# Two-layer block: feed-forward, DFT convolution, memory attention and causal attention

A Trainium2 kernel in Tile, and a series of changes to it. Each change is traced through the code, then its result is given.

The kernel streams its weights through `wp` as `raw` chunks and splits each half chunk into a rounded high part `wh` on the scalar engine and a remainder `wl` on the vector engine, so that F32R matmuls rebuild near-fp32 products. `make` puts split halves into `state["made"]` ahead of use, and `half_chunk` pops them for the feed-forward, column, memory and output matmuls. Products collect in PSUM tiles of 512 fp32 columns under the tags "mm", "sc" and "aux", and `both_halves` adds the left and right 256 columns. Memory attention of layer 0 runs as two generators, `pairs[0]` and `pairs[1]`, which `go` advances between column matmuls. Data dependencies are tracked per tile access in traced order, and `in_order` adds issue-order edges for the engines named in `state["order"]`.

## The inputs

The reference program's inputs, by name, type and shape:

~~~text
x: float32 [1, 256, 1024]
mem: float32 [1, 256, 1024]
positions: int32 [1, 256]
ffn1_norm_g: float32 [2, 1024]
ffn1_w_gate: float32 [2, 1024, 2816]
ffn1_w_up: float32 [2, 1024, 2816]
ffn1_w_down: float32 [2, 2816, 1024]
mix_norm_g: float32 [2, 1024]
mem_norm_g: float32 [2, 1024]
w_mem_kv: float32 [2, 1024, 512]
mem_q_norm_g: float32 [2, 64]
mem_k_norm_g: float32 [2, 64]
w_o: float32 [2, 1024, 1024]
ffn2_norm_g: float32 [2, 1024]
ffn2_w_gate: float32 [2, 1024, 2816]
ffn2_w_up: float32 [2, 1024, 2816]
ffn2_w_down: float32 [2, 2816, 1024]
a_w_in: float32 [1, 1024, 1792]
a_dw_kernel: float32 [1, 31, 1, 768]
a_dw_bias: float32 [1, 768]
a_ln_g: float32 [1, 768]
a_ln_b: float32 [1, 768]
kv_norm_g: float32 [1024]
w_kv: float32 [1024, 1536]
k_norm_g: float32 [64]
b_w_in: float32 [1, 1024, 1024]
b_q_norm_g: float32 [1, 64]
~~~

## The kernel

This version passes the check below. Parts that the changes do not touch are left out, as marked.

~~~python
from contextlib import ExitStack
import numpy as np
import concourse.bass as bass
import concourse.tile as tile
from concourse import mybir
from concourse._compat import with_exitstack
F32 = mybir.dt.float32
F32R = mybir.dt.float32r
BF16 = mybir.dt.bfloat16
I32 = mybir.dt.int32
AF = mybir.ActivationFunctionType
ALU = mybir.AluOpType
AX = mybir.AxisListType
P = 128
DM = 1024
KD = DM // P
SEQ = 256
NT = SEQ // P
DFF = 2816
KF = DFF // P
HD = 64
MEM_HEADS = 4
MW = MEM_HEADS * HD
PW = DM - MW
BH = PW // HD
NPAIR = BH // 2
CC = PW // P
TAPS = 31
PAD = TAPS - 1
ROT = 16
HALF = ROT // 2
EPS = 1e-6
SCALE = HD ** -0.5
CH = 2048
HC = 1024
NB = 2 * MW
WARM = 10
MASKED = 1e30
GROUP = 512
REST = PW - GROUP
FREQS = P // 2
BLOCK = P - PAD
BLOCKS = (SEQ + BLOCK - 1) // BLOCK
WINDOWS = ((0, 0), (0, 1), (1, 1), (1, 2))
D_SPEC = 0
D_FWD = HC
D_INV = D_FWD + len(WINDOWS) * P
ND = D_INV + BLOCK
TERMS = 3 * 32
MEM_AT = 9
# ... lines 51 to 67 left out
AHEAD = 3
POOL_NORM = (1,)
OUT_KS = (6, 7, 0, 1, 2, 3, 4, 5)
INV_FREQ = [float.fromhex(h) for h in (
    "0x1.0000000000000p+0", "0x1.8d27600000000p-3", "0x1.3411900000000p-5", "0x1.ddee9e0000000p-8",
    "0x1.72ba420000000p-10", "0x1.1f91f00000000p-12", "0x1.be21880000000p-15", "0x1.5a0f4e0000000p-17")]
TWO_PI = 6.283185307179586
# ... lines 75 to 77 left out
ROUND = 12582912.0
V_FFN1, V_MIX, V_MEM, V_FFN2, V_KV = 0, 16, 32, 48, 64
V_CB = 72
V_LG = V_CB + CC
V_LB = V_LG + CC
V_QG = V_LB + CC
NV = V_QG + 2
G_MQ, G_MK, G_K, G_Q = 0, 1, 3, 4
NG = 5
C_ID, C_MASK, C_FREQ = 0, P, 2 * P
NCONST = 2 * P + HALF
@with_exitstack
def tile_kernel(ctx: ExitStack, tc: tile.TileContext, w, xT, memT, pos, vec, hg, const, spec, out):
    nc = tc.nc
    cp = ctx.enter_context(tc.tile_pool(name="cp", bufs=1))
    wp = ctx.enter_context(tc.tile_pool(name="wp", bufs=3))
    yp = ctx.enter_context(tc.tile_pool(name="yp", bufs=2))
    tp = ctx.enter_context(tc.tile_pool(name="tp", bufs=2))
    ps = ctx.enter_context(tc.tile_pool(name="ps", bufs=2, space=bass.MemoryType.PSUM))
    cst = cp.tile([P, NCONST], F32, name="cst")
    vt = cp.tile([P, NV], F32, name="vt")
    gt = cp.tile([P, NG * HD], F32, name="gt")
    pt = cp.tile([P, NT], I32, name="pt")
    x = cp.tile([P, KD, SEQ], F32, name="x")
    mT = cp.tile([P, KD, SEQ], F32, name="mT", tag="t8k")
    ident = cst[:, C_ID:C_ID + P]
    busy = cp.tile([P, 512], BF16, name="busy")
    nc.vector.memset(busy, 1.0)
    pw = ps.tile([P, 512], F32, name="pw", tag="sc", bufs=2)
    for i in range(WARM):
        nc.tensor.matmul(pw, busy[:, :P], busy, start=True, stop=True)
    onec = cp.tile([P, 1], F32, name="onec")
    nc.vector.memset(onec, 1.0 / DM)
    warm = cp.tile([P, 1], F32, name="warm")
    nc.scalar.dma_start(vt[:, :V_CB], vec[:, :V_CB])
    raw0 = wp.tile([P, CH], F32, name="raw0", tag="raw", bufs=3)
    q = HC // 2
    for tiles, cols in ((slice(0, 1), slice(0, q)), (slice(1, 2), slice(q, HC)), (slice(2, 4), slice(HC, CH)),
                        (slice(4, KD), None)):
        nc.sync.dma_start(x[:, tiles], xT[:, tiles])
        if cols is not None:
            nc.sync.dma_start(raw0[:, cols], w[0][:, cols])
    nc.scalar.activation(warm, onec, AF.Silu)
    onel = cp.tile([P, 1], F32, name="onel")
    nc.vector.memset(onel, 1.0 / PW)
    onem = cp.tile([P, P], F32, name="onem")
    nc.vector.memset(onem, 1.0 / PW)
    mhalf = cp.tile([P, 16], F32, name="mhalf")
    nc.vector.memset(mhalf, -0.5)
    state = {"chunk": 0, "half": 0, "raw": None, "order": "", "last": {}, "between": None, "made": []}
    class Ordered:
        def __init__(self, engine, key):
            self.engine, self.key = engine, key
        def __getattr__(self, name):
            f = getattr(self.engine, name)
            def call(*a, **k):
                i = f(*a, **k)
                return in_order(self.key, i) if self.key in state["order"] else i
            return call
    dve, act, gps = Ordered(nc.vector, "V"), Ordered(nc.scalar, "A"), Ordered(nc.gpsimd, "G")
    def A(i):
        return in_order("A", i)
    def V(i):
        return in_order("V", i)
    def behind(i, other):
        tc.add_manual_dep(i.ins, other.ins.name,
                          mybir.DependencyInfo(mybir.DependencyClass.NoSync, mybir.DependencyReason.DATA),
                          reason="issue order")
    def in_order(engine, i):
        last = state["last"].get(engine)
        if engine in state["order"] and last is not None and last is not i:
            behind(i, last)
        state["last"][engine] = i
        return i
    def tables(func):
        behind(nc.scalar.activation(warm, onec, func), state["func"])
    def mmul(*a, **k):
        return in_order("P", nc.tensor.matmul(*a, **k))
    def transp(*a, **k):
        i = in_order("P", nc.tensor.transpose(*a, **k))
        if state["between"] is not None:
            behind(i, state["between"])
            state["between"] = i
    def load_chunk(n):
        if n == 0:
            return raw0
        raw = wp.tile([P, CH], F32, name=f"raw{n}", tag="raw", bufs=3)
# ... lines 165 to 170 left out
    def half_hi():
# ... lines 172 to 175 left out
        wh = wp.tile([P, HC], F32R, name=f"wh{n}_{h}", tag="wh", bufs=4)
        wl = wp.tile([P, HC], F32R, name=f"wl{n}_{h}", tag="wl", bufs=4)
# ... lines 178 to 180 left out
        def hi(s):
            state["act"] = act.activation(wh[:, s], raw[:, s], AF.Copy)
            return state["act"]
        def lo(s):
            state["dve"] = dve.tensor_tensor(wl[:, s], raw[:, s], wh[:, s].bitcast(F32), op=ALU.subtract)
            return state["dve"]
        return wh, wl, parts, hi, lo
    def make(n):
        for _ in range(n):
            wh, wl, parts, hi, lo = half_hi()
            for s in parts:
                hi(s)
                lo(s)
            state["made"].append((wh, wl))
    def half_chunk():
        if not state["made"]:
            make(1)
        return state["made"].pop(0)
    def tiles_of(n_half):
        for n in range(n_half):
            wh, wl = half_chunk()
            for i in range(8):
                yield wh[:, i * P:(i + 1) * P], wl[:, i * P:(i + 1) * P]
    def mm3(o, wt, y, k, first, last, **kw):
        h, l = wt
        i = mmul(o, h, y[:, k, 0], start=first, stop=False, **kw)
        mmul(o, h, y[:, k, 1], start=False, stop=False, **kw)
        mmul(o, l, y[:, k, 0], start=False, stop=last, **kw)
        return i
    def mm_hi(o, wt, y, k, first):
        return mmul(o, wt[0], y[:, k].rearrange("p a s -> p (a s)"), start=first, stop=False)
    def mm_lo(o, wt, y, k, last):
        return mmul(o[:, :SEQ], wt[1], y[:, k, 0], start=False, stop=last)
    def mm2(o, wt, y, k, first, last):
        mm_hi(o, wt, y, k, first)
        mm_lo(o, wt, y, k, last)
    def mm_run(o, run, y, first, last, turns={}):
        i = None
        for k, wt in run:
            before, i = i, mm_hi(o, wt, y, k, k == first)
            if turns.get(k) is not None:
                state["between"] = i
                turns[k]()
                i, state["between"] = state["between"], None
            elif before is not None:
                behind(i, before)
        for k, wt in run:
            before, i = i, mm_lo(o, wt, y, k, k == last)
            behind(i, before)
    def mm_group2(o, y, turns):
        mm_run(o, list(enumerate(tiles_of(1))), y, 0, KD - 1, turns)
    def both_halves(name, o, tag):
        c = tp.tile([P, SEQ], F32, name=name + "c", tag="cvq")
        act.activation(c, o[:, SEQ:], AF.Copy)
        a = tp.tile([P, SEQ], F32, name=name, tag=tag)
        dve.tensor_tensor(a, o[:, :SEQ], c, op=ALU.add)
        return a
    def mm3_tok(o, wh, wl, y, t, k, c, first, last):
        s = slice(t * P, (t + 1) * P)
        mmul(o, y[:, k, 0, s], wh[:, c], start=first, stop=False)
        mmul(o, y[:, k, 0, s], wl[:, c], start=False, stop=False)
        mmul(o, y[:, k, 1, s], wh[:, c], start=False, stop=last)
    def psum(name, tag="mm", bufs=4):
        return ps.tile([P, 512], F32, name=name, tag=tag, bufs=bufs)
    def y_tiles(name):
        return yp.tile([P, KD, 2, SEQ], F32R, name=name, tag="y")
    def scaled_split(y, src, k, g, on_dve=False):
# ... lines 248 to 250 left out
        else:
            h = act.activation(yh[:, k], src, AF.Copy, scale=vt[:, g + k:g + k + 1])
        return h, dve.scalar_tensor_tensor(yl[:, k], src, vt[:, g + k:g + k + 1], yh[:, k].bitcast(F32),
                                                 op0=ALU.mult, op1=ALU.subtract)
    def square_sum(name, acc, src, first, adder=gps):
        if first:
            act.activation(acc, src, AF.Square)
        else:
            sq = tp.tile([P, SEQ], F32, name=name, tag="sq")
            act.activation(sq, src, AF.Square)
            adder.tensor_tensor(acc, acc, sq, op=ALU.add)
    def mean_cols(name, acc):
# ... lines 263 to 265 left out
        v = tp.tile([P, NT], F32, name=name + "v", tag="rv")
# ... lines 267 to 269 left out
    def rstd_cols(name, acc):
        v = mean_cols(name, acc)
        r = tp.tile([P, NT], F32, name=name, tag="rc", bufs=3)
        gps.tensor_tensor(r, v, mhalf[:, :NT], op=ALU.pow)
        return r
    def query_eps(name, v):
        e = cp.tile([P, NT], F32, name=name, tag="qe")
        dve.tensor_scalar(e, v, HD * EPS, None, op0=ALU.mult)
        return e
    def bcast_rows(name, r):
# ... lines 280 to 283 left out
        rb = tp.tile([P, SEQ], F32, name=name, tag="rb")
        dve.tensor_copy(rb, pb[:, :SEQ])
        return rb
    def new_acc(name):
        return tp.tile([P, SEQ], F32, name=name, tag="acc")
    def ffn(name, y, acc, nexts, store=False, quick=False, hook=None, after=None, hook_down=None, r=None, plan=None):
        plan = plan or {}
        rows_at = [j for (j, _, _), what in plan.items() if what == "rows"]
        hs = cp.tile([P, KF, 2, SEQ], F32R, name=name + "hs", tag="hs")
# ... lines 293 to 296 left out
        def mean():
            norm["r"] = rstd_cols(name + "nr", acc)
        def rows():
            norm["rb"] = bcast_rows(name + "nb", norm["r"])
        def planned(j, which):
            return {k: {"mean": mean, "rows": rows}.get(what, what) for (jj, w_, k), what in plan.items()
                    if (jj, w_) == (j, which)}
        def gated(j, g, h, rb):
            dve.tensor_tensor(g, g, rb, op=ALU.mult)
            s = tp.tile([P, SEQ], F32, name=f"{name}s{j}", tag="s")
# ... lines 307 to 312 left out
        for j in range(KF):
# ... lines 314 to 317 left out
            if first and j == 0:
                four = [psum(f"{name}{'gu'[i % 2]}{i // 2}") for i in range(4)]
                it = tiles_of(4)
                for k in range(KD):
                    for o in four:
                        mm2(o, next(it), y, k, k == 0, k == KD - 1)
                acc = new_acc(name + "acc0")
                behind(nc.scalar.dma_start(cst, const), state["act"])
                sq = cp.tile([P, KD, SEQ], F32, name="sq0", tag="kv")
                for k in range(KD):
                    act.activation(sq[:, k], x[:, k], AF.Square)
                n = KD
                while n > 1:
# ... lines 331 to 334 left out
                    if n == KD // 2:
                        behind(add, state["dve"])
            if first and j < 2:
                pg, pu = four[2 * j:2 * j + 2]
            else:
                at = ("sc", 2) if first and j == 2 else ()
                pg, pu = psum(f"{name}g{j}", *at), psum(f"{name}u{j}", *at)
                if j == 0:
                    wts = [list(tiles_of(1)) for _ in range(2)]
                    for ks in (range(KD - 1), (KD - 1,)):
                        for o, wt in zip((pg, pu), wts):
                            mm_run(o, [(k, wt[k]) for k in ks], y, 0, KD - 1)
                elif j == 1:
                    for o in (pg, pu):
                        for k, wt in enumerate(tiles_of(1)):
                            mm2(o, wt, y, k, k == 0, k == KD - 1)
                else:
                    mm_group2(pg, y, planned(j, "g"))
                    mm_group2(pu, y, planned(j, "u"))
            if j == 0 and "mean" not in plan.values() and r is None:
                mean()
            if rb is None and j < rows_at[0]:
                halves[j] = pg, pu
                if j < 2:
                    halves[j] = both_halves(f"{name}gs{j}", pg, "g"), both_halves(f"{name}h{j}", pu, "h")
                continue
            if rb is None:
                rb = norm["rb"]
            halves[j] = pg, pu
            for i in sorted(halves):
                g, h = halves.pop(i)
                if i > 1 or not rows_at:
                    g, h = both_halves(f"{name}gs{i}", g, "g"), (lambda i=i, h=h: both_halves(f"{name}h{i}", h, "h"))
                gated(i, g, h, rb)
# ... lines 369 to 371 left out
        acc = new_acc(name + "acc")
        it = tiles_of(KD * KF // 8)
        for m in range(KD):
            po = psum(f"{name}o{m}")
            if hook_down:
                with tc.issue_after(state["act"].ins):
                    hook_down(m)
            both_sums = m < KD - 1
            runs = []
            for k in range(KF):
                if both_sums:
                    if k == 0 or (m * KF + k) % 8 == 0:
                        runs.append([])
                    runs[-1].append((k, next(it)))
                else:
                    mm3(po[:, :SEQ], next(it), hs, k, k == 0, k == KF - 1)
            for run in runs:
                mm_run(po, run, hs, 0, KF - 1)
            if both_sums:
                d = both_halves(f"{name}d{m}", po, "g")
                dve.scalar_tensor_tensor(d, d, 0.5, rb, op0=ALU.mult, op1=ALU.mult)
            else:
                d = tp.tile([P, SEQ], F32, name=f"{name}d{m}", tag="g")
                dve.scalar_tensor_tensor(d, po[:, :SEQ], 0.5, rb, op0=ALU.mult, op1=ALU.mult)
            dve.tensor_tensor(x[:, m], d, x[:, m], op=ALU.add)
            if store:
                nc.sync.dma_start(out[m], x[:, m])
                continue
            last = quick and m == KD - 1
            if last:
                square_sum(f"{name}q{m}", acc, x[:, m], False, dve)
            for yy, g in zip(ys, nexts):
                state["ends"] = scaled_split(yy, x[:, m], m, g, last)
            if not last:
                square_sum(f"{name}q{m}", acc, x[:, m], m == 0)
        return ys, acc
    def heads_norm(name, t, n):
        sq = tp.tile([P, MW], F32, name=name + "q", tag="sq")
        act.activation(sq[:, :n * HD], t, AF.Square)
        ms = tp.tile([P, 4], F32, name=name + "m", tag="ms")
        dve.tensor_reduce(ms[:, :n], sq[:, :n * HD].rearrange("p (h d) -> p h d", d=HD), axis=AX.X, op=ALU.add)
        return ms
    def rope(name, q, cos, sin, a=None, b=None, on=lambda i: i):
        n, h = q.shape[1:3]
        if a is None:
            a = tp.tile([P, n, h, ROT], F32, name=name + "a", tag="ra")
            b = tp.tile([P, n, h, ROT], F32, name=name + "b", tag="rbb")
        def heads(table):
            return table[:, :, None, :].to_broadcast([P, n, h, table.shape[2]])
# ... lines 421 to 423 left out
        on(dve.tensor_tensor(q[:, :, :, :ROT], a, b, op=ALU.add))
    def gain_b(g, n):
        return gt[:, None, g * HD:(g + 1) * HD].to_broadcast([P, n, HD])
    def to_heads_T(name, src, dst, pair0, t, tag="aux", scale=1.0):
        pp = psum(name, tag, 2)
        for i in range(2):
            transp(pp[:, i * P:(i + 1) * P], src[:, i * P:(i + 1) * P], ident)
        act.activation(dst[:, pair0:pair0 + 2, t * P:(t + 1) * P],
                             pp[:, :2 * P].rearrange("p (a b) -> p a b", a=2), AF.Copy, scale=scale)
# ... lines 433 to 445 left out
    def keys(name, r, g, dst, pair0, rot, defer=None, gq=None):
        scale = 1.0 if gq is None else vt[:, V_QG + gq:V_QG + gq + 1]
        def use(t, o):
            normed(t, taken_out(t, o))
        def taken_out(t, o):
            tt = tp.tile([P, MW], F32, name=f"{name}t{t}", tag="tok")
            act.activation(tt, o, AF.Copy, scale=r[:, t:t + 1])
            return tt
        def normed(t, tt):
            ms = heads_norm(f"{name}s{t}", tt, 4)
            v = tp.tile([P, 4], F32, name=f"{name}v{t}", tag="hv")
            dve.tensor_scalar(v, ms, 1.0 / HD, EPS, op0=ALU.mult, op1=ALU.add)
            rk = tp.tile([P, 4], F32, name=f"{name}r{t}", tag="hr")
            gps.tensor_tensor(rk, v, mhalf[:, :4], op=ALU.pow)
            t3 = tt.rearrange("p (h d) -> p h d", d=HD)
            dve.tensor_tensor(t3, t3, rk[:, :, None].to_broadcast([P, 4, HD]), op=ALU.mult)
            gps.tensor_tensor(t3, t3, gain_b(g, 4), op=ALU.mult)
            if rot:
                rope(f"{name}o{t}", t3[:, None], cosT[:, t:t + 1], sinT[:, t:t + 1])
            def turn():
                to_heads_T(f"{name}p{t}", tt, dst, pair0, t, scale=scale)
            if defer is None:
                turn()
            else:
                defer.append(turn)
        use.taken_out, use.normed = taken_out, normed
        return use
    def values(name, r, dst, col0):
        def use(t, o):
            act.activation(dst[:, t, col0:col0 + MW], o, AF.Copy, scale=r[:, t:t + 1])
        return use
    def attend_pair(name, qT, kT, v, vcol0, pair, causal, tag, done, pr, pT, o_tag=("mm", 4), pp_tag="aux"):
        hs = [slice(e * HD, (e + 1) * HD) for e in range(2)]
        S = [psum(f"{name}s{e}", tag, 2) for e in range(2)]
        spans = ((0, P), (P, 3 * P)) if causal else ((0, SEQ), (SEQ, 2 * SEQ))
        width = spans[1][1]
        opened = []
        for t, (lo, hi) in enumerate(spans):
            for e in range(2):
                i = mmul(S[e][:, lo:hi], qT[hs[e], pair, t * P:(t + 1) * P], kT[hs[e], pair, :hi - lo],
                         start=t == 0 or not causal, stop=not causal, skip_group_check=causal)
                if t:
                    behind(i, opened[e])
                opened.append(i)
        if causal:
            for e in range(2):
                mmul(S[e].rearrange("p (a b) -> p a b", b=2 * P)[:, :, :P], identb,
                     maskb[:, None, :].to_broadcast([P, 2, P]), start=False, stop=True, skip_group_check=True)
        yield
        nb = [tp.tile([P, NT], F32, name=f"{name}n{e}", tag="nb", bufs=4) for e in range(2)]
        for e in range(2):
            if causal:
                for t, (lo, hi) in enumerate(spans):
                    in_order("V", dve.tensor_reduce(nb[e][:, t:t + 1], S[e][:, lo:hi], axis=AX.X, op=ALU.min))
            else:
                in_order("V", dve.tensor_reduce(nb[e], S[e].rearrange("p (t k) -> p t k", t=NT), axis=AX.X,
                                                      op=ALU.min))
        yield
        sm = [tp.tile([P, NT], F32, name=f"{name}u{e}", tag="sm", bufs=4) for e in range(2)]
        for e in range(2):
            for t, (lo, hi) in enumerate(spans):
                state["func"] = in_order("A", act.activation(
                    pr[e][:, lo:hi], S[e][:, lo:hi], AF.Exp, bias=nb[e][:, t:t + 1], scale=-1.0,
                    accum_out=sm[e][:, t:t + 1]))
        yield
        for e in range(2):
            rs = tp.tile([P, NT], F32, name=f"{name}rs{e}", tag="rs", bufs=4)
            in_order("V", dve.reciprocal(rs, sm[e]))
            for t, (lo, hi) in enumerate(spans):
                in_order("V", dve.tensor_scalar(pr[e][:, lo:hi], pr[e][:, lo:hi], rs[:, t:t + 1], None,
                                                      op0=ALU.mult))
        yield
# ... lines 518 to 522 left out
        for e in range(2):
            for src, dst in blocks:
                transp(pp[e][:, dst:dst + P], pr[e][:, src:src + P], ident)
        yield
        in_order("A", act.activation(pT[0][:, :width], pp[0][:, :width], AF.Copy))
        if causal:
            in_order("A", act.activation(pT[1][:, :width], pp[1][:, :width], AF.Copy))
        else:
            in_order("V", dve.tensor_copy(pT[1][:, :width], pp[1][:, :width]))
        yield
        o = psum(name + "o", *o_tag)
        vc = [slice(vcol0 + e * HD, vcol0 + (e + 1) * HD) for e in range(2)]
        for e in range(2):
            mmul(o[hs[e], :SEQ], v[:, 0, vc[e]], pT[e][:, :SEQ], start=True, stop=False)
        for e in range(2):
            if causal:
                mmul(o[hs[e], P:SEQ], v[:, 1, vc[e]], pT[e][:, SEQ:SEQ + P], start=False, stop=True)
            else:
                mmul(o[hs[e], :SEQ], v[:, 1, vc[e]], pT[e][:, SEQ:], start=False, stop=True)
        yield
        done(o[:, :SEQ])
        yield
    def go(head, n):
        for _ in range(n):
            next(head)
    def mem_prep(layer, y, ks):
        for k in ks:
            scaled_split(y, mT[:, k], k, V_MEM + layer * KD)
        return y
    def mem_kv(layer, y, rm):
        kT = cp.tile([P, 2, SEQ], F32, name=f"mk{layer}", tag="mk")
        v = cp.tile([P, NT, MW], F32, name=f"mv{layer}", tag="mv")
        proj(f"mkv{layer}", y, keys(f"mk{layer}", rm, G_MK + layer, kT, 0, False), values(f"mv{layer}", rm, v, 0))
        return kT, v
    def mem_kv_steps(name, mw, *uses):
        os_ = [psum(f"{name}{t}") for t in range(NT)]
        n = MW * len(uses)
        per = HC // n
        for k0 in range(0, KD, per):
            wh, wl = half_chunk()
            for t in range(NT):
                for i in range(per):
                    k = k0 + i
                    mm3_tok(os_[t][:, :n], wh, wl, mw, t, k, slice(i * n, (i + 1) * n), k == 0, k == KD - 1)
                    if k == KD - 1:
                        for u, use in enumerate(uses):
                            use(t, os_[t][:, u * MW:(u + 1) * MW])
                    yield
    def out_end(m, o, ys, acc, g, name):
        dve.tensor_tensor(x[:, m], o, x[:, m], op=ALU.add)
        scaled_split(ys, x[:, m], m, g)
        square_sum(f"{name}q{m}", acc, x[:, m], m == 0)
# ... lines 575 to 578 left out
    def prepare(j):
# ... lines 580 to 589 left out
        if j == 13:
            pm = psum("cbm", "aux", 2)
            mmul(pm[:, :CC], onem, vt[:, V_CB:V_CB + CC], start=True, stop=True)
            total = tp.tile([P, 1], F32, name="cbt", tag="cbt", bufs=1)
# ... lines 594 to 598 left out
        if j == 14:
            posf = cp.tile([P, NT], F32, name="posf")
            dve.tensor_copy(posf, pt)
            ang = cp.tile([P, NT, HALF], F32, name="ang")
            for i in range(NT):
                dve.tensor_scalar(ang[:, i], cst[:, C_FREQ:C_FREQ + HALF], posf[:, i:i + 1], None, op0=ALU.mult)
            for shift, dst in ((0.25, cosT), (0.0, sinT)):
                kk = tp.tile([P, NT, HALF], F32, name="kk", tag="kk")
                dve.tensor_scalar(kk, ang, 1.0 / TWO_PI, shift, op0=ALU.mult, op1=ALU.add)
                dve.tensor_scalar(kk, kk, ROUND, ROUND, op0=ALU.add, op1=ALU.subtract)
                rr = tp.tile([P, NT, HALF], F32, name="rr", tag="rr")
# ... lines 610 to 625 left out
        if j == 5:
# ... lines 627 to 630 left out
            dft.append(cp.tile([P, ND], F32, name="dft", tag="kv"))
# ... lines 632 to 634 left out
        macc = tp.tile([P, SEQ], F32, name="macc", tag="macc", bufs=1)
# ... lines 636 to 638 left out
    identb = cp.tile([P, P], BF16, name="identb")
    maskb = cp.tile([P, P], BF16, name="maskb")
    cosT = cp.tile([P, NT, ROT], F32, name="cosT")
    sinT = cp.tile([P, NT, ROT], F32, name="sinT")
    cosQ = cp.tile([P, NT, ROT], F32, name="cosQ")
    sinQ = cp.tile([P, NT, ROT], F32, name="sinQ")
    rm = cp.tile([P, NT], F32, name="rm")
    dft = []
    cb = cp.tile([P, CC], F32, name="cb")
    fwd = cp.tile([P, 2, len(WINDOWS) * P], F32R, name="fwd")
    my1 = []
    def memory1(m):
        if not my1:
            my1.append(y_tiles("my1"))
        mem_prep(1, my1[0], (m,))
    (y,), acc = ffn("a", y, None, (V_MIX,), quick=True, hook=prepare, after=AF.Exp, hook_down=memory1,
                    plan={(2, "u", 1): "mean", (3, "g", 3): "rows"})
    hc = cp.tile([P, KF * 2 * SEQ], F32, name="hc", tag="hs")
# ... lines 657 to 675 left out
    rows = cp.tile([P, 2, 2, SEQ], F32R, name="rows")
# ... lines 677 to 679 left out
    def taps():
        wc = wp.tile([P, HC], F32R, name="wc", tag="wh", bufs=4)
# ... lines 682 to 696 left out
    def columns(name, os_, n=GROUP, keep=0):
        per = HC // n
        for k0 in range(0, KD, per):
            wh, wl = half_chunk()
            for t in range(NT):
                for i in range(per):
                    mm3_tok(os_[t][:, :n], wh, wl, y, t, k0 + i, slice(i * n, (i + 1) * n), k0 + i == 0,
                            k0 + i == KD - 1)
                yield
    def gate(t, o, cols):
        state["func"] = act.activation(tok[:, t, cols], o, AF.Sigmoid, scale=rr["r"][:, t:t + 1])
    def glu(t, o, cols):
        dve.scalar_tensor_tensor(tok[:, t, cols], o, rr["r"][:, t:t + 1], tok[:, t, cols], op0=ALU.mult,
                                       op1=ALU.mult)
# ... lines 711 to 716 left out
    def forward(hl, cols, outs):
        n = cols.stop - cols.start
        hi, lo = hl
        for b in range(BLOCKS):
            mine = [(i, t) for i, (t, bb) in enumerate(WINDOWS) if bb == b]
            for j, (i, t) in enumerate(mine):
                s, f = slice(t * n, (t + 1) * n), slice(i * P, (i + 1) * P)
                mmul(outs[b], fwd[:, 0, f], hi[:, s], start=j == 0, stop=False)
                mmul(outs[b], fwd[:, 0, f], lo[:, s], start=False, stop=False)
                mmul(outs[b], fwd[:, 1, f], hi[:, s], start=False, stop=j == len(mine) - 1)
            yield
    def product(cols, outs, b):
        for q in range(2):
            act.activation(swap[q * FREQS:(q + 1) * FREQS, b, cols],
                           outs[b][(1 - q) * FREQS:(2 - q) * FREQS], AF.Copy)
        dve.tensor_tensor(prod[:, b, cols], outs[b], spectra[:, 0, cols], op=ALU.mult)
        dve.tensor_tensor(swap[:, b, cols], swap[:, b, cols], spectra[:, 1, cols], op=ALU.mult)
        dve.scalar_tensor_tensor(prod[:, b, cols], prod[:, b, cols], 1.0, swap[:, b, cols], op0=ALU.mult, op1=ALU.add,
                                 accum_out=sums[:, int(cols.start > 0), b:b + 1])
    def center():
        dve.tensor_tensor(sums[:, 0], sums[:, 0], sums[:, 1], op=ALU.add)
        dve.tensor_scalar(sums[:, 0], sums[:, 0], -1.0 / PW, None, op0=ALU.mult)
    def centered(b):
        dve.tensor_scalar(prod[:, b], prod[:, b], sums[:, 0, b:b + 1], None, op0=ALU.add)
# ... lines 741 to 746 left out
    qT = cp.tile([P, 2, SEQ], F32, name="q0T", tag="q0T")
    kT, v = kv0
    rr = {}
    first, rest = slice(0, GROUP), slice(GROUP, PW)
    heads_o = {}
    def keep(i):
        def done(o):
            heads_o[i] = o
        return done
    def to_rows(i):
        act.activation(rows[:, i, 0], heads_o[i], AF.Copy)
        dve.tensor_tensor(rows[:, i, 1], heads_o[i], rows[:, i, 0].bitcast(F32), op=ALU.subtract)
    pairs = [attend_pair(f"am0{i}", qT, kT, v, i * P, i, False, ("sc", "aux")[i], keep(i),
                         [prs[:, 2 * i + e] for e in range(2)], [pTs[:, 2 * i + e] for e in range(2)], ("sc", 2),
                         ("sc", "aux")[i])
             for i in range(2)]
    mem_turns = []
    def units(head, n):
        for _ in range(n):
            next(head, None)
    def queries0(t):
        o = mq[t][:, :MW]
        ms = heads_norm(f"mq0s{t}", o, 4)
        qg = tp.tile([P, MW], F32, name=f"mq0t{t}", tag="tok")
        q3 = qg.rearrange("p (h d) -> p h d", d=HD)
        dve.tensor_tensor(q3, o.rearrange("p (h d) -> p h d", d=HD), gain_b(G_MQ, 4), op=ALU.mult)
        v_ = tp.tile([P, 4], F32, name=f"mq0v{t}", tag="hv")
        dve.tensor_scalar(v_, ms, rr["e"][:, t:t + 1], None, op0=ALU.add)
        c = tp.tile([P, 4], F32, name=f"mq0c{t}", tag="hr")
        gps.tensor_tensor(c, v_, mhalf[:, :4], op=ALU.pow)
        def scaled():
            dve.tensor_tensor(q3, q3, c[:, :, None].to_broadcast([P, 4, HD]), op=ALU.mult)
        def turn():
            to_heads_T(f"mq0p{t}", qg, qT, 0, t, "sc")
        return scaled, turn
    state["order"] = "P"
    make(2)
    wc = taps()
    make(1)
    mq = [psum(f"mq0{t}") for t in range(NT)]
    head = columns("mq0", mq, MW)
    units(head, 2)
    spectrum(wc)
    units(head, 2)
    make(1)
    rr["v"] = mean_cols("cnr", acc)
    rr["r"] = tp.tile([P, NT], F32, name="cnr", tag="rc", bufs=3)
    gps.tensor_tensor(rr["r"], rr["v"], mhalf[:, :NT], op=ALU.pow)
    rr["e"] = query_eps("cne", rr["v"])
    state["order"] = "PVA"
    q2 = [queries0(t) for t in range(NT)]
    make(1)
    for scaled, _ in q2:
        scaled()
    make(1)
    pg = [psum(f"cg{t}") for t in range(NT)]
    head = columns("cg", pg)
    units(head, 4)
    for _, turn in q2:
        turn()
    units(head, 2)
    go(pairs[0], 1)
    go(pairs[1], 1)
    make(2)
    go(pairs[0], 2)
    go(pairs[1], 2)
    units(head, 9)
    go(pairs[0], 1)
    make(1)
    go(pairs[1], 1)
    tables(AF.Sigmoid)
    for t in range(NT):
        gate(t, pg[t], first)
    pa = [psum(f"ca{t}") for t in range(NT)]
    head = columns("ca", pa)
    units(head, 2)
    go(pairs[0], 2)
    units(head, 1)
    go(pairs[1], 2)
    make(1)
    units(head, 2)
    go(pairs[0], 1)
    make(1)
    units(head, 1)
    go(pairs[1], 1)
    make(1)
    go(pairs[0], 1)
    go(pairs[1], 1)
    make(1)
    to_rows(0)
    to_rows(1)
    units(head, 9)
    split = cp.tile([P, NT * 2 * PW], F32R, name="split", tag="kv")
    hf = split[:, :2 * GROUP], split[:, 2 * GROUP:4 * GROUP]
    hr = split[:, 4 * GROUP:4 * GROUP + 2 * REST], split[:, 4 * GROUP + 2 * REST:4 * GROUP + 4 * REST]
    for t in range(NT):
        glu(t, pa[t], first)
        parts(t, hf, first)
    make(1)
    pr = [psum(f"cr{t}") for t in range(NT)]
    head = columns("cr", pr)
    units(head, 2)
    of = [psum("cx0", "sc", 2), psum("cx1", "sc", 2), psum("cx2", "aux", 2)]
    units(forward(hf, first, of), BLOCKS)
    product(first, of, 0)
    product(first, of, 1)
    make(1)
    product(first, of, 2)
    make(1)
    units(head, 9)
    for t in range(NT):
        gate(t, pr[t][:, REST:], rest)
        glu(t, pr[t][:, :REST], rest)
        parts(t, hr, rest)
    make(1)
    tables(AF.Silu)
    late_uses = []
    def later(u):
        def use(t, o):
            late_uses.append((u, t, o))
        return use
    mem1 = mem_kv_steps("mkv1", my1[0], later(0), later(1))
    go(mem1, 4)
    os_ = [o[:, :REST] for o in (psum("cx3", "sc", 2), psum("cx4", "sc", 2), psum("cx5", "aux", 2))]
    units(forward(hr, rest, os_), BLOCKS)
    for b in range(BLOCKS):
        product(rest, os_, b)
    center()
    for b in range(BLOCKS):
        centered(b)
    go(mem1, 8)
    make(1)
    po = [psum("cy0", "aux", 2), psum("cy1", "aux", 2), psum("cy2", "sc", 2), psum("cy3", "sc", 2), psum("cy4"), psum("cy5")]
    pv = psum("lnv", "aux", 2)
    def variance(c):
        for i in range(NT):
            mmul(pv[:, i:i + 1], sqs[:, c, i * P:(i + 1) * P], onel, start=c == 0 and i == 0, stop=c == CC - 1,
                 skip_group_check=True)
    for c in range(CC):
# ... lines 886 to 893 left out
    vc = tp.tile([P, NT], F32, name="lnvc", tag="rv")
    dve.tensor_scalar(vc, pv[:, :NT], EPS, None, op0=ALU.add)
    rl = tp.tile([P, NT], F32, name="lnr", tag="rc", bufs=3)
# ... lines 897 to 899 left out
    kvs = cp.tile([P, (2 * NPAIR + 4) * SEQ], F32, name="kvs", tag="kv")
# ... lines 901 to 915 left out
    def out_part(i):
        src = (rows, i - CC) if i >= CC else (cat, i)
        for m in range(AHEAD):
            mm2(opened[m], outs[m][i], *src, i == CC, i == CC - 1)
# ... lines 920 to 925 left out
    def z_of(c):
        ln[c] = tp.tile([P, SEQ], F32, name=f"lz{c}", tag="g")
        dve.tensor_tensor(ln[c], cv[:, c], rlb[:, :SEQ], op=ALU.mult)
    z_of(0)
    z_of(1)
    for c in range(CC):
        p_ = tp.tile([P, SEQ], F32, name=f"lp{c}", tag="s")
# ... lines 933 to 949 left out
    acc = new_acc("oaacc")
    def out_m(m, po):
        out_end(m, both_halves(f"oad{m}", po, "g") if m < KD - 1 else po[:, :SEQ], ys, acc, V_FFN2, "oa")
    for m in range(AHEAD):
# ... lines 954 to 978 left out
    qT = cp.tile([P, KD, SEQ], F32, name="q1T", tag="t8k")
    cat = y_tiles("cat1")
    ys = y_tiles("oby")
    room = cp.tile([P, KF * 2 * SEQ], F32, name="room", tag="hs")
# ... lines 983 to 992 left out
    def step(name):
        def add(f):
            steps[name] = f
        return add
    def G(i):
        return in_order("G", i)
# ... lines 999 to 1010 left out
        def _(i=i):
            for s in halves[i][2]:
                j = V(halves[i][4](s))
            if i == 3:
                behind(j, state["ends"][1])
    eps = place(NT)
    @step("rq")
    def _():
        steps["rq_sum"] = psum("rqp", "aux", 2)
        for t in range(NT):
            mmul(steps["rq_sum"][:, t:t + 1], acc[:, t * P:(t + 1) * P], onec, start=True, stop=True)
    @step("re")
    def _():
        V(dve.tensor_scalar(eps, steps["rq_sum"][:, :NT], EPS, HD * EPS, op0=ALU.add, op1=ALU.mult))
    def queries1(name, u, pair0, rot):
        q = place(NT, 4, HD)
        sq, ms, c = place(NT, 4, HD), place(NT, 4), place(NT, 4)
        at = {}
        def product(half, t):
            wh, wl = halves[2 * u + half][:2]
            o = at["o"][:, t * MW:(t + 1) * MW]
            for i in range(KD // 2):
                k = half * KD // 2 + i
                s, cols = slice(t * P, (t + 1) * P), slice(i * MW, (i + 1) * MW)
                j = mmul(o, y[:, k, 0, s], wh[:, cols], start=k == 0 and t == 0, stop=False, skip_group_check=True)
                if k == 0 and t == 0:
                    at["first"] = j
                elif k == 0:
                    behind(j, at["first"])
                mmul(o, y[:, k, 0, s], wl[:, cols], start=False, stop=False, skip_group_check=True)
                mmul(o, y[:, k, 1, s], wh[:, cols], start=False, stop=k == KD - 1, skip_group_check=True)
        @step(f"{name}.a")
        def _():
            at["o"] = psum(f"{name}J")
            for t in range(NT):
                product(0, t)
        for t in range(NT):
            @step(f"{name}.b{t}")
            def _(t=t):
                product(1, t)
            def o3(t):
                return at["o"][:, t * MW:(t + 1) * MW].rearrange("p (h d) -> p h d", d=HD)
            @step(f"{name}.sq{t}")
            def _(t=t):
                A(act.activation(sq[:, t], o3(t), AF.Square))
            @step(f"{name}.rd{t}")
            def _(t=t):
                V(dve.tensor_reduce(ms[:, t], sq[:, t], axis=AX.X, op=ALU.add))
                V(dve.tensor_scalar(ms[:, t], ms[:, t], eps[:, t:t + 1], None, op0=ALU.add))
            @step(f"{name}.pw{t}")
            def _(t=t):
                G(gps.tensor_tensor(c[:, t], ms[:, t], mhalf[:, :4], op=ALU.pow))
            @step(f"{name}.sc{t}")
            def _(t=t):
                V(dve.tensor_tensor(q[:, t], o3(t), c[:, t, :, None].to_broadcast([P, 4, HD]), op=ALU.mult))
# ... lines 1066 to 1068 left out
            def _():
                rope(name, q, cosQ, sinQ, ra, rb_, V)
# ... lines 1071 to 1078 left out
        def _():
            A(act.activation(qT[:, pair0:pair0 + 2].rearrange("p a s -> p (a s)"), at["T"], AF.Copy))
    prs = [[place(2 * SEQ) for _ in range(2)] for _ in range(2)]
    pTs = [place(2 * SEQ) for _ in range(2)]
    def heads_pair(name, p, qT, kT, v, pair, causal, kc):
# ... lines 1084 to 1091 left out
        def _():
            S = at["S"] = [psum(f"{name}s{e}", *(("mm", 4) if p % 2 else ("sc", 2))) for e in range(2)]
# ... lines 1094 to 1105 left out
        for e in range(2):
            @step(f"{name}.mn{e}")
            def _(e=e):
                S = at["S"][e]
# ... lines 1110 to 1115 left out
            def _(e=e):
                for t, (lo, hi) in enumerate(spans):
                    state["func"] = A(act.activation(pr[e][:, lo:hi], at["S"][e][:, lo:hi], AF.Exp,
                                                           bias=nb[e][:, t:t + 1], scale=-1.0,
                                                           accum_out=sm[e][:, t:t + 1]))
            def divide(e, on, keep):
                for t, (lo, hi) in enumerate(spans):
                    keep(on.tensor_scalar(pr[e][:, lo:hi], pr[e][:, lo:hi], rs[e][:, t:t + 1], None, op0=ALU.mult))
            if causal and e in POOL_NORM:
                @step(f"{name}.rc{e}")
                def _(e=e):
                    V(dve.reciprocal(rs[e], sm[e]))
                @step(f"{name}.nm{e}")
                def _(e=e):
                    divide(e, gps, lambda i: i)
            else:
                @step(f"{name}.nm{e}")
                def _(e=e):
                    V(dve.reciprocal(rs[e], sm[e]))
                    divide(e, dve, lambda i: i)
# ... lines 1136 to 1145 left out
            def _(e=e):
                if causal or e == 0:
                    A(act.activation(pTs[e][:, :width], at[e][:, :width], AF.Copy))
                else:
                    V(dve.tensor_copy(pTs[e][:, :width], at[e][:, :width]))
# ... lines 1151 to 1161 left out
        def _():
            A(act.activation(cat[:, kc, 0], at["o"][:, :SEQ], AF.Copy))
        @step(f"{name}.lo")
        def _():
            V(dve.tensor_tensor(cat[:, kc, 1], at["o"][:, :SEQ], cat[:, kc, 0].bitcast(F32), op=ALU.subtract))
    @step("tab")
    def _():
        A(act.activation(warm, onec, AF.Silu))
# ... lines 1170 to 1174 left out
        def product(h, i):
            wh, wl = halves[8 + 4 * h + mp][:2]
            for j, k in enumerate(OUT_KS[4 * h:4 * h + 4]):
                s = slice((i * 4 + j) * P, (i * 4 + j + 1) * P)
                opens = h == 0 and j == 0
                first = mm3(at["o"][:, i * SEQ:(i + 1) * SEQ], (wh[:, s], wl[:, s]), cat, k, opens and i == 0,
                            h == 1 and j == 3, skip_group_check=True)
                if opens and i == 0:
                    at["first"] = first
                elif opens:
                    behind(first, at["first"])
        @step(f"x{mp}.0")
        def _():
            at["o"] = psum(f"obo{mp}")
            for i in range(2):
                product(0, i)
# ... lines 1191 to 1193 left out
            def _(i=i):
                product(1, i)
            @step(f"e{m}.x")
            def _(m=m, i=i):
                V(dve.tensor_tensor(x[:, m], at["o"][:, i * SEQ:(i + 1) * SEQ], x[:, m], op=ALU.add))
            gm = vt[:, V_FFN2 + KD + m:V_FFN2 + KD + m + 1]
            @step(f"e{m}.h")
            def _(m=m, gm=gm):
                A(act.activation(ys[:, m, 0], x[:, m], AF.Copy, scale=gm))
            @step(f"e{m}.l")
            def _(m=m, gm=gm):
                V(dve.scalar_tensor_tensor(ys[:, m, 1], x[:, m], gm, ys[:, m, 0].bitcast(F32), op0=ALU.mult,
                                                 op1=ALU.subtract))
            @step(f"e{m}.q")
            def _(m=m):
                A(act.activation(squares[:, m], x[:, m], AF.Square))
# ... lines 1210 to 1231 left out
def _pack_weights(np_, d):
    parts = []
    def a_tiles(m, ks, ncol):
        return m.reshape(ks, P, ncol, P).transpose(1, 2, 0, 3)
    def chunks(t):
        t = t.reshape(P, -1, CH)
        parts.append(t.transpose(1, 0, 2))
    def pair(m0, m1, n):
        a, b = a_tiles(m0, KD, n), a_tiles(m1, KD, n)
        chunks(np_.stack([a, b], axis=2))
    def blocks(m, n):
        return m.reshape(KD, P, m.shape[1] // n, n).transpose(1, 2, 0, 3)
    def cols(m, n=NB):
        chunks(blocks(m, n))
    def out_w(m):
        chunks(a_tiles(m, KD, KD))
    def out_pairs(m):
        t = a_tiles(m, KD, KD)[:, :, list(OUT_KS)].reshape(P, KD, 2, 4, P)
        chunks(t.transpose(0, 2, 1, 3, 4))
# ... lines 1251 to 1276 left out
def _pack_vectors(np_, d):
    def c(v):
        return v.reshape(-1, P).T
# ... lines 1280 to 1284 left out
    parts.append(np_.tile(np_.stack([d["mem_q_norm_g"][1], d["b_q_norm_g"][0]], axis=1), (2, 1)))
# ... lines 1286 to 1288 left out
    def rows(n):
        a = 2 * np_.pi / P * f[:, None] * n[None, :]
        t = np_.concatenate([np_.cos(a), -np_.sin(a)], axis=0)
        t[FREQS] = np_.cos(np_.pi * n)
        return t
# ... lines 1294 to 1318 left out
def kernel(**inputs):
# ... lines 1320 to 1322 left out
    def tr(a):
        return np.ascontiguousarray(a[0].T.reshape(KD, P, SEQ).transpose(1, 0, 2))
# ... lines 1325 to 1337 left out
    args = [nc.dram_tensor(f"in_{n}", a.shape, mybir.dt.from_np(a.dtype), kind="ExternalInput").ap()
            for n, a in arrays.items()]
    out = nc.dram_tensor("out", (KD, P, SEQ), F32, kind="ExternalOutput").ap()
# ... lines 1341 to 1346 left out
~~~

## The check

Each version is built for the chip and then run in the instruction-level simulator with its race detector on. The run must end, and the outputs must be finite and agree with the reference within bounds. A version can fail by a data race (a PSUM bank conflict among them), a semaphore race, a deadlock, NaN or inf, wrong values, a read of memory that it has not written, or a refusal by the build. The simulator fills memory that was never written with NaN and refuses most reads of bytes that still belong to an earlier tile. Tile gives a tile its slot at its first write; tiles of one tag take their slots in the order in which the code first writes them, while other ready work may be reordered; a deadlock over slots is found when the kernel is built.

## Change 1, to the kernel above

~~~diff
--- before.py
+++ after.py
@@ -343,11 +343,8 @@
                     wts = [list(tiles_of(1)) for _ in range(2)]
                     for ks in (range(KD - 1), (KD - 1,)):
                         for o, wt in zip((pg, pu), wts):
-                            mm_run(o, [(k, wt[k]) for k in ks], y, 0, KD - 1)
-                elif j == 1:
-                    for o in (pg, pu):
-                        for k, wt in enumerate(tiles_of(1)):
-                            mm2(o, wt, y, k, k == 0, k == KD - 1)
+                            for k in ks:
+                                mm2(o, wt[k], y, k, k == 0, k == KD - 1)
                 else:
                     mm_group2(pg, y, planned(j, "g"))
                     mm_group2(pu, y, planned(j, "u"))
~~~

The change issues each gate and up tile at `j == 0` as a `mm2` pair instead of through `mm_run`, and drops the `j == 1` branch so that step uses `mm_group2`. Two things are to be checked: whether in `pg` and `pu` the `start=True` matmul at `j == 0` precedes every accumulating one, and whether at `j == 1` `planned` and `mm_run` cover every `k` once with matching flags.

`mm2` emits `mm_hi`, which writes all 512 columns of its tile with `start=k == 0`, and then `mm_lo`, which adds into `o[:, :SEQ]`. The first `ks` is `range(KD - 1)`, so `pg` receives k = 0 to 6, then `pu` does, and k = 7 follows for each. The `start=True` matmul is the first write of either tile, and every later one overlaps its columns, so write-after-write tracking keeps it first. Each `psum` tile is 2 KiB per partition, a whole bank. The Trainium skill, "PSUM — Partial Sum Buffer", says `first_mm` clears bits only in the bank it writes, so opening `pu` leaves `pg` accumulating.

At `j == 1`, `planned` keeps entries whose `(jj, w_)` match; the printed plan of `ffn("a", ...)` names j = 2 and 3. An entry in `turns` inserts work and skips no k. `tiles_of(1)` yields eight tiles, so `mm_run` issues eight `mm_hi`, with start at k = 0, then eight `mm_lo`, with stop at k = 7. Its `behind` edges all point to instructions traced earlier. The gate call pops its half chunk before the up call, so the weights match.

Verdict: it passes the check.

Result: the version passed the check.

## Change 2, on top of change 1

~~~diff
--- before.py
+++ after.py
@@ -131,8 +131,7 @@
         def __getattr__(self, name):
             f = getattr(self.engine, name)
             def call(*a, **k):
-                i = f(*a, **k)
-                return in_order(self.key, i) if self.key in state["order"] else i
+                return in_order(self.key, f(*a, **k))
             return call
     dve, act, gps = Ordered(nc.vector, "V"), Ordered(nc.scalar, "A"), Ordered(nc.gpsimd, "G")
     def A(i):
@@ -207,28 +206,22 @@
         mmul(o, h, y[:, k, 1], start=False, stop=False, **kw)
         mmul(o, l, y[:, k, 0], start=False, stop=last, **kw)
         return i
-    def mm_hi(o, wt, y, k, first):
-        return mmul(o, wt[0], y[:, k].rearrange("p a s -> p (a s)"), start=first, stop=False)
-    def mm_lo(o, wt, y, k, last):
-        return mmul(o[:, :SEQ], wt[1], y[:, k, 0], start=False, stop=last)
-    def mm2(o, wt, y, k, first, last):
-        mm_hi(o, wt, y, k, first)
-        mm_lo(o, wt, y, k, last)
-    def mm_run(o, run, y, first, last, turns={}):
-        i = None
-        for k, wt in run:
-            before, i = i, mm_hi(o, wt, y, k, k == first)
-            if turns.get(k) is not None:
-                state["between"] = i
-                turns[k]()
-                i, state["between"] = state["between"], None
-            elif before is not None:
-                behind(i, before)
-        for k, wt in run:
-            before, i = i, mm_lo(o, wt, y, k, k == last)
-            behind(i, before)
+    def mm2(o, wt, y, k, first, last, turn=None):
+        h, l = wt
+        a = mmul(o, h, y[:, k].rearrange("p a s -> p (a s)"), start=first, stop=False)
+        if turn is not None:
+            state["between"] = a
+            turn()
+            last_turn, state["between"] = state["between"], None
+        b = mmul(o[:, :SEQ], l, y[:, k, 0], start=False, stop=last)
+        if turn is not None:
+            behind(b, last_turn)
+    def mm_group(o, y):
+        for k, wt in enumerate(tiles_of(1)):
+            mm3(o[:, :SEQ], wt, y, k, k == 0, k == KD - 1)
     def mm_group2(o, y, turns):
-        mm_run(o, list(enumerate(tiles_of(1))), y, 0, KD - 1, turns)
+        for k, wt in enumerate(tiles_of(1)):
+            mm2(o, wt, y, k, k == 0, k == KD - 1, turns.get(k))
     def both_halves(name, o, tag):
         c = tp.tile([P, SEQ], F32, name=name + "c", tag="cvq")
         act.activation(c, o[:, SEQ:], AF.Copy)
@@ -374,16 +367,11 @@
                 with tc.issue_after(state["act"].ins):
                     hook_down(m)
             both_sums = m < KD - 1
-            runs = []
             for k in range(KF):
                 if both_sums:
-                    if k == 0 or (m * KF + k) % 8 == 0:
-                        runs.append([])
-                    runs[-1].append((k, next(it)))
+                    mm2(po, next(it), hs, k, k == 0, k == KF - 1)
                 else:
                     mm3(po[:, :SEQ], next(it), hs, k, k == 0, k == KF - 1)
-            for run in runs:
-                mm_run(po, run, hs, 0, KF - 1)
             if both_sums:
                 d = both_halves(f"{name}d{m}", po, "g")
                 dve.scalar_tensor_tensor(d, d, 0.5, rb, op0=ALU.mult, op1=ALU.mult)
@@ -470,6 +458,21 @@
     def values(name, r, dst, col0):
         def use(t, o):
             act.activation(dst[:, t, col0:col0 + MW], o, AF.Copy, scale=r[:, t:t + 1])
+        return use
+    def queries(name, e, g, dst, pair0, defer):
+        def use(t, o):
+            ms = heads_norm(f"{name}s{t}", o, 4)
+            qg = tp.tile([P, MW], F32, name=f"{name}t{t}", tag="tok")
+            q3 = qg.rearrange("p (h d) -> p h d", d=HD)
+            dve.tensor_tensor(q3, o.rearrange("p (h d) -> p h d", d=HD), gain_b(g, 4), op=ALU.mult)
+            v = tp.tile([P, 4], F32, name=f"{name}v{t}", tag="hv")
+            dve.tensor_scalar(v, ms, e[:, t:t + 1], None, op0=ALU.add)
+            c = tp.tile([P, 4], F32, name=f"{name}c{t}", tag="hr")
+            gps.tensor_tensor(c, v, mhalf[:, :4], op=ALU.pow)
+            def turn():
+                dve.tensor_tensor(q3, q3, c[:, :, None].to_broadcast([P, 4, HD]), op=ALU.mult)
+                to_heads_T(f"{name}p{t}", qg, dst, pair0, t, "sc")
+            defer.append(turn)
         return use
     def attend_pair(name, qT, kT, v, vcol0, pair, causal, tag, done, pr, pT, o_tag=("mm", 4), pp_tag="aux"):
         hs = [slice(e * HD, (e + 1) * HD) for e in range(2)]
@@ -754,9 +757,14 @@
         act.activation(rows[:, i, 0], heads_o[i], AF.Copy)
         dve.tensor_tensor(rows[:, i, 1], heads_o[i], rows[:, i, 0].bitcast(F32), op=ALU.subtract)
     pairs = [attend_pair(f"am0{i}", qT, kT, v, i * P, i, False, ("sc", "aux")[i], keep(i),
-                         [prs[:, 2 * i + e] for e in range(2)], [pTs[:, 2 * i + e] for e in range(2)], ("sc", 2),
+                         [prs[:, 2 * i + e] for e in range(2)], [pTs[:, e] for e in range(2)], ("sc", 2),
                          ("sc", "aux")[i])
              for i in range(2)]
+    kvs = cp.tile([P, (2 * NPAIR + 4) * SEQ], F32, name="kvs", tag="kv")
+    kTs = kvs[:, :NPAIR * SEQ].rearrange("p (a s) -> p a s", a=NPAIR)
+    vs = kvs[:, NPAIR * SEQ:2 * NPAIR * SEQ].rearrange("p (t c) -> p t c", t=NT)
+    kv1 = (kvs[:, 2 * NPAIR * SEQ:(2 * NPAIR + 2) * SEQ].rearrange("p (a s) -> p a s", a=2),
+           kvs[:, (2 * NPAIR + 2) * SEQ:].rearrange("p (t c) -> p t c", t=NT))
     mem_turns = []
     def units(head, n):
         for _ in range(n):
~~~

The change replaces `mm_run` with interleaved `mm2`, makes `Ordered` always call `in_order`, adds helpers, indexes `pTs` by `e` alone and declares `kvs` before the pairs run. Two things are to be checked: whether the early `kvs` leaves the "kv" slot available to `split`, and whether `pairs[0]` finishes reading its `pTs` blocks before `pairs[1]` writes them.

`cp` has `bufs=1`, so the tiles of tag "kv" share one slot, and a tile takes it at its first write. The early `kvs = cp.tile(...)` and the three statements after it only create a tile and views. The pairs take their keys and values from `kT, v = kv0`, and `kvs` is bound anew by the later `cp.tile` line after `rl`. The early declaration takes nothing from `split`.

Both generators now receive `[pTs[:, e] for e in range(2)]`, the same two blocks. In `attend_pair` the sixth step copies `pp` into `pT[e][:, :width]`, with `width` = 512, and the seventh issues the `o` matmuls. `pairs[0]` is advanced by 1, 2, 1 and 2, which ends with its sixth step. After `units(head, 1)`, `go(pairs[1], 2)` runs the sixth step of `pairs[1]` and overwrites both blocks in full. Only then does `go(pairs[0], 1)` issue the seventh.

Accesses are ordered as traced, so there is no race: the `o` of pair 0 multiplies its own `v` columns by the probabilities of pair 1. `to_rows(0)` passes these wrong sums into `rows`, which `out_part` multiplies.

Verdict: it gives wrong values.

Result: the version gave wrong values.

~~~text
output 0 (1, 256, 1024): relative error 2.905e-01 (under 2e-2 is asked for); farthest at (0, 169, 981): -11.683395385742188 for -132.81787109375
~~~

## Change 3, on top of change 1

~~~diff
--- before.py
+++ after.py
@@ -207,28 +207,23 @@
         mmul(o, h, y[:, k, 1], start=False, stop=False, **kw)
         mmul(o, l, y[:, k, 0], start=False, stop=last, **kw)
         return i
-    def mm_hi(o, wt, y, k, first):
-        return mmul(o, wt[0], y[:, k].rearrange("p a s -> p (a s)"), start=first, stop=False)
-    def mm_lo(o, wt, y, k, last):
-        return mmul(o[:, :SEQ], wt[1], y[:, k, 0], start=False, stop=last)
-    def mm2(o, wt, y, k, first, last):
-        mm_hi(o, wt, y, k, first)
-        mm_lo(o, wt, y, k, last)
-    def mm_run(o, run, y, first, last, turns={}):
-        i = None
-        for k, wt in run:
-            before, i = i, mm_hi(o, wt, y, k, k == first)
-            if turns.get(k) is not None:
-                state["between"] = i
-                turns[k]()
-                i, state["between"] = state["between"], None
-            elif before is not None:
-                behind(i, before)
-        for k, wt in run:
-            before, i = i, mm_lo(o, wt, y, k, k == last)
-            behind(i, before)
+    def mm2(o, wt, y, k, first, last, turn=None):
+        h, l = wt
+        a = mmul(o, h, y[:, k].rearrange("p a s -> p (a s)"), start=first, stop=False)
+        if turn is not None:
+            state["between"] = a
+            turn()
+            last_turn, state["between"] = state["between"], None
+        b = mmul(o[:, :SEQ], l, y[:, k, 0], start=False, stop=last)
+        if turn is not None:
+            behind(b, last_turn)
+    def mm2_lo_first(o, wt, y, k, last):
+        h, l = wt
+        mmul(o[:, :SEQ], l, y[:, k, 0], start=False, stop=False)
+        mmul(o, h, y[:, k].rearrange("p a s -> p (a s)"), start=False, stop=last)
     def mm_group2(o, y, turns):
-        mm_run(o, list(enumerate(tiles_of(1))), y, 0, KD - 1, turns)
+        for k, wt in enumerate(tiles_of(1)):
+            mm2(o, wt, y, k, k == 0, k == KD - 1, turns.get(k))
     def both_halves(name, o, tag):
         c = tp.tile([P, SEQ], F32, name=name + "c", tag="cvq")
         act.activation(c, o[:, SEQ:], AF.Copy)
@@ -374,16 +369,13 @@
                 with tc.issue_after(state["act"].ins):
                     hook_down(m)
             both_sums = m < KD - 1
-            runs = []
             for k in range(KF):
-                if both_sums:
-                    if k == 0 or (m * KF + k) % 8 == 0:
-                        runs.append([])
-                    runs[-1].append((k, next(it)))
+                if both_sums and k % 2:
+                    mm2_lo_first(po, next(it), hs, k, k == KF - 1)
+                elif both_sums:
+                    mm2(po, next(it), hs, k, k == 0, False)
                 else:
                     mm3(po[:, :SEQ], next(it), hs, k, k == 0, k == KF - 1)
-            for run in runs:
-                mm_run(po, run, hs, 0, KF - 1)
             if both_sums:
                 d = both_halves(f"{name}d{m}", po, "g")
                 dve.scalar_tensor_tensor(d, d, 0.5, rb, op0=ALU.mult, op1=ALU.mult)
~~~

The change replaces `mm_run` with a per-tile `mm2` that takes an optional turn, and alternates `mm2` with `mm2_lo_first` in the down projection. Two things are to be checked: whether each `po` opens with `start=True` over both halves and accumulates every product before `both_halves` reads it, and whether the `behind` edges around `turn()` in `mm2` agree with the data dependencies and PSUM slots.

For m below 7 `both_sums` holds. k = 0 is even and goes to `mm2`, whose first matmul writes all 512 columns of `po` with `start=True`. Each of the 22 values of k contributes one high matmul over 512 columns and one low matmul over `[:, :SEQ]`. k = 21 is odd, so `mm2_lo_first` ends the tile with a full-width matmul and `stop=True`. All 44 overlap on the left half, so the opening one stays first, and `both_halves` reads columns they wrote, a read-after-write dependency. At m = 7 `mm3` fills, and the code reads, only `po[:, :SEQ]`.

In `mm2` with a turn, `transp` puts each transpose behind `state["between"]`, and `b` goes behind the last one. Without a transpose `last_turn` is `a`, which `b` already follows by overlap. Every edge points to an earlier traced instruction, as the data dependencies do, so no circle forms. `dve.tensor_copy(rb, pb[:, :SEQ])` reads nothing that `b` writes. In the version it starts from the next high matmul waited for the turn, so `o` was held across it already; the slots demanded during the turn are unchanged.

Verdict: it passes the check.

Result: the version passed the check.

## Change 4, on top of change 3

~~~diff
--- before.py
+++ after.py
@@ -746,9 +746,14 @@
         act.activation(rows[:, i, 0], heads_o[i], AF.Copy)
         dve.tensor_tensor(rows[:, i, 1], heads_o[i], rows[:, i, 0].bitcast(F32), op=ALU.subtract)
     pairs = [attend_pair(f"am0{i}", qT, kT, v, i * P, i, False, ("sc", "aux")[i], keep(i),
-                         [prs[:, 2 * i + e] for e in range(2)], [pTs[:, 2 * i + e] for e in range(2)], ("sc", 2),
+                         [prs[:, 2 * i + e] for e in range(2)], [pTs[:, e] for e in range(2)], ("sc", 2),
                          ("sc", "aux")[i])
              for i in range(2)]
+    kvs = cp.tile([P, (2 * NPAIR + 4) * SEQ], F32, name="kvs", tag="kv")
+    kTs = kvs[:, :NPAIR * SEQ].rearrange("p (a s) -> p a s", a=NPAIR)
+    vs = kvs[:, NPAIR * SEQ:2 * NPAIR * SEQ].rearrange("p (t c) -> p t c", t=NT)
+    kv1 = (kvs[:, 2 * NPAIR * SEQ:(2 * NPAIR + 2) * SEQ].rearrange("p (a s) -> p a s", a=2),
+           kvs[:, (2 * NPAIR + 2) * SEQ:].rearrange("p (t c) -> p t c", t=NT))
     mem_turns = []
     def units(head, n):
         for _ in range(n):
~~~

The change indexes `pTs` by `e` alone for both attention pairs and declares `kvs`, with its views `kTs`, `vs` and `kv1`, before the pairs run. Two things are to be checked: whether the `o` matmuls of `pairs[0]` read their `pTs` blocks before `pairs[1]` copies into them, and whether the early `kvs` of tag "kv" leaves that slot available to `split`.

The list handed to each generator is now `[pTs[:, e] for e in range(2)]`, which does not contain `i`, so `pairs[0]` and `pairs[1]` hold the same two blocks. `attend_pair` fills `pT[0]` and `pT[1]` before its sixth `yield`, 512 columns each, and reads them in the `o` matmuls before its seventh. The calls `go(pairs[0], ...)` with 1, 2, 1 and 2 bring `pairs[0]` to its sixth `yield`. `go(pairs[1], 2)` then brings `pairs[1]` there, and its copies replace both blocks. The next `go(pairs[0], 1)`, after `make(1)` and `units(head, 2)`, traces the `o` matmuls of `pairs[0]`. They are the first readers of its blocks, and the data is already gone.

The `kvs` tile added before `mem_turns` gets no slot from `cp.tile`; a slot comes with a first write. The pairs read `kv0`, and `kvs` is assigned again after `rl`, so `split` finds tag "kv" as it did.

Dependencies follow traced order, so nothing races. `heads_o[0]` holds pair 0 values weighted by the probabilities of pair 1, and `to_rows(0)` carries wrong values into the output projection.

Verdict: it gives wrong values.

Result: the version gave wrong values.

~~~text
output 0 (1, 256, 1024): relative error 2.905e-01 (under 2e-2 is asked for); farthest at (0, 169, 981): -11.68359375 for -132.81787109375
~~~

## Change 5, on top of change 3

~~~diff
--- before.py
+++ after.py
@@ -746,9 +746,14 @@
         act.activation(rows[:, i, 0], heads_o[i], AF.Copy)
         dve.tensor_tensor(rows[:, i, 1], heads_o[i], rows[:, i, 0].bitcast(F32), op=ALU.subtract)
     pairs = [attend_pair(f"am0{i}", qT, kT, v, i * P, i, False, ("sc", "aux")[i], keep(i),
-                         [prs[:, 2 * i + e] for e in range(2)], [pTs[:, 2 * i + e] for e in range(2)], ("sc", 2),
+                         [prs[:, 2 * i + e] for e in range(2)], [pTs[:, e] for e in range(2)], ("sc", 2),
                          ("sc", "aux")[i])
              for i in range(2)]
+    kvs = cp.tile([P, (2 * NPAIR + 4) * SEQ], F32, name="kvs", tag="kv")
+    kTs = kvs[:, :NPAIR * SEQ].rearrange("p (a s) -> p a s", a=NPAIR)
+    vs = kvs[:, NPAIR * SEQ:2 * NPAIR * SEQ].rearrange("p (t c) -> p t c", t=NT)
+    kv1 = (kvs[:, 2 * NPAIR * SEQ:(2 * NPAIR + 2) * SEQ].rearrange("p (a s) -> p a s", a=2),
+           kvs[:, (2 * NPAIR + 2) * SEQ:].rearrange("p (t c) -> p t c", t=NT))
     mem_turns = []
     def units(head, n):
         for _ in range(n):
@@ -796,19 +801,20 @@
     units(head, 2)
     go(pairs[0], 1)
     go(pairs[1], 1)
-    make(2)
+    make(1)
     go(pairs[0], 2)
     go(pairs[1], 2)
     units(head, 9)
-    go(pairs[0], 1)
-    make(1)
-    go(pairs[1], 1)
+    make(1)
+    for pair in pairs:
+        go(pair, 1)
     tables(AF.Sigmoid)
     for t in range(NT):
         gate(t, pg[t], first)
+    make(1)
     pa = [psum(f"ca{t}") for t in range(NT)]
     head = columns("ca", pa)
-    units(head, 2)
+    units(head, 1)
     go(pairs[0], 2)
     units(head, 1)
     go(pairs[1], 2)
~~~

The change indexes `pTs` by `e` alone, declares `kvs` and its views earlier, and moves `make` calls and one `ca` unit around the pair steps. Two things are to be checked: whether the `wh` and `wl` slots needed by the moved `make` calls are freed by matmuls not waiting on them, and whether `pTs` holds the data of `pairs[0]` until its `o` matmuls have read it.

Three single `make(1)` calls replace a `make(2)` and a `make(1)`, so the number of halves is unchanged. Counting the printed calls from `make(2)` under `state["order"] = "P"`, the point that the moved unit tightens is the `make(1)` before `to_rows(0)`. The third and fourth halves of `ca` and two halves of `cr` then hold the four `wh` slots, and a fifth is wanted. The third `ca` half is freed by its t = 1 matmuls in `units(head, 9)`. On the tensor engine these follow the `o` matmuls of `pairs[1]`, whose `pTs` copies were traced before this `make`. They do not wait for it, so no circle closes.

Both pairs receive `[pTs[:, e] for e in range(2)]`, identical blocks. `go(pairs[0], 2)` after the first `ca` unit runs the fifth and sixth steps, ending with the copies into `pT`. One unit later `go(pairs[1], 2)` copies 512 columns into each of the same blocks. The `o` matmuls of `pairs[0]` are its seventh step, traced after that by `go(pairs[0], 1)`. They multiply the `v` columns of pair 0 by the probabilities of pair 1, and `to_rows(0)` stores the wrong sums.

Verdict: it gives wrong values.

Result: the version gave wrong values.

~~~text
output 0 (1, 256, 1024): relative error 2.905e-01 (under 2e-2 is asked for); farthest at (0, 169, 981): -11.68359375 for -132.81744384765625
~~~
